# A change to a kernel

A Trainium2 kernel in raw Bass for eight cores. Each change is traced through the code before it is run; then its result is given, and at the end why.

## The inputs

From the reference program:

~~~python
D_MODEL = 1024
BATCH = 16
SEQ = 256
DEPTH = 4
DEC_BATCH = 8
DEC_SEQ = 1024
PAST_LEN = 256
GRID_W = 64
N_HEADS = 8
N_KV_HEADS = 2
HEAD_DIM = 64
GQA_GROUP = N_HEADS // N_KV_HEADS
ATTN_W = N_HEADS * HEAD_DIM
KV_W = N_KV_HEADS * HEAD_DIM
POOL_WINDOWS = (2, 4, 8, 16)
N_POOL_GROUPS = 4
POOL_W = D_MODEL // 2
POOL_GROUP_W = POOL_W // N_POOL_GROUPS
MIX_W = ATTN_W + POOL_W
IN_W = ATTN_W + 2 * KV_W + POOL_W
D_FF = 2816
CONV_W = 3
WINDOW = 128
BLOCK = 128
ROPE_BASE = 10000.0
LN_EPS = 1e-5
DEEPNORM_ALPHA = (2 * DEPTH) ** 0.25
DEEPNORM_BETA = (8 * DEPTH) ** -0.25
ATTN_SCALE = HEAD_DIM ** -0.5
NEG_INF = -1e30
def setup_inputs(seed: int = 0) -> dict:
    key = jax.random.key(seed)
    ks = jax.random.split(key, 24)
    f32 = jnp.float32
    def nrm(k, shape, scale):
        return jax.random.normal(k, shape, f32) * scale
    x_prompt = nrm(ks[0], (BATCH, SEQ, D_MODEL), 1.0)
    x_sample = nrm(ks[1], (DEC_BATCH, DEC_SEQ, D_MODEL), 1.0)
    cache_k = nrm(ks[2], (DEC_BATCH, DEPTH, PAST_LEN, N_KV_HEADS, HEAD_DIM), 1.0)
    cache_v = nrm(ks[3], (DEC_BATCH, DEPTH, PAST_LEN, N_KV_HEADS, HEAD_DIM), DEEPNORM_BETA)
    c = nrm(ks[4], (DEC_BATCH, D_MODEL), 1.0)
    c_ctx = nrm(ks[5], (D_MODEL,), 1.0)
    w_mod = nrm(ks[6], (DEPTH, D_MODEL, 6 * D_MODEL), 0.5 * D_MODEL ** -0.5)
    b_mod = nrm(ks[7], (DEPTH, 6 * D_MODEL), 0.01)
    cols = jnp.arange(IN_W)
    v_cols = (cols >= ATTN_W + KV_W) & (cols < ATTN_W + 2 * KV_W)
    w_in = nrm(ks[8], (DEPTH, D_MODEL, IN_W), D_MODEL ** -0.5) * jnp.where(v_cols, DEEPNORM_BETA, 1.0)
    attn_sink = nrm(ks[9], (DEPTH, N_HEADS), 0.5)
    w_pool = nrm(ks[10], (DEPTH, N_POOL_GROUPS, POOL_GROUP_W, POOL_GROUP_W), POOL_GROUP_W ** -0.5)
    pool_scale = 1.0 + nrm(ks[11], (DEPTH, POOL_W), 0.1)
    w_out = nrm(ks[12], (DEPTH, MIX_W, D_MODEL), DEEPNORM_BETA * MIX_W ** -0.5)
    ln1_g = 1.0 + nrm(ks[13], (DEPTH, D_MODEL), 0.05)
    ln1_b = nrm(ks[14], (DEPTH, D_MODEL), 0.02)
    w_up = nrm(ks[15], (DEPTH, D_MODEL, 2 * D_FF), D_MODEL ** -0.5)
    conv_w = jnp.array([0.0, 1.0, 0.0], f32)[None, :, None] + nrm(ks[16], (DEPTH, CONV_W, 2 * D_FF), 0.3)
    conv_b = nrm(ks[17], (DEPTH, 2 * D_FF), 0.02)
    w_down = nrm(ks[18], (DEPTH, D_FF, D_MODEL), DEEPNORM_BETA * D_FF ** -0.5)
    ln2_g = 1.0 + nrm(ks[19], (DEPTH, D_MODEL), 0.05)
    ln2_b = nrm(ks[20], (DEPTH, D_MODEL), 0.02)
    return {'x_prompt': x_prompt, 'x_sample': x_sample, 'cache_k': cache_k, 'cache_v': cache_v,
            'c': c, 'c_ctx': c_ctx, 'w_mod': w_mod, 'b_mod': b_mod, 'w_in': w_in,
            'attn_sink': attn_sink, 'w_pool': w_pool, 'pool_scale': pool_scale, 'w_out': w_out,
            'ln1_g': ln1_g, 'ln1_b': ln1_b, 'w_up': w_up, 'conv_w': conv_w, 'conv_b': conv_b,
            'w_down': w_down, 'ln2_g': ln2_g, 'ln2_b': ln2_b}
~~~

## The kernel

This version passes the check below. Parts that the changes do not touch are left out, as marked.

~~~python
from contextlib import ExitStack
import numpy as np
import concourse.bass as bass
import concourse.mybir as mybir
from concourse.bass_utils import run_bass_kernel_spmd
F32 = mybir.dt.float32
BF16 = mybir.dt.bfloat16
AF = mybir.ActivationFunctionType
ALU = mybir.AluOpType
DEPTH = 4
D = 1024
NTOK = 1536
ALPHA = (2 * DEPTH) ** 0.25
EPSP = 1e-5 / (ALPHA * ALPHA)
# ... lines 15 to 17 left out
HALF_PAIRS = (14, 8)
V_BMOD = 0
V_PSC = 192
V_LN1G = 208
V_LN1B = 240
V_LN2G = 272
V_LN2B = 304
V_CW = 336
V_CB = 864
V_COND = 1040
V_ROWS = 1152
K_A1, K_B1, K_G1P, K_G2P, K_A2, K_B2, K_OP1, K_OP2 = range(8)
# ... lines 30 to 35 left out
    def up(self, key, by=1):
        self.n += by
        self.at[key] = self.n
        return self.h, by
class Dry:
    def then_inc(self, h, by):
        return self
    def matmul(self, *a, **k):
        return self
# ... lines 45 to 51 left out
    def wait_ge(self, sem, key):
        if not self.real:
            return
        v = sem.at[key]
        if v > self.met.get(sem.name, 0):
            self.met[sem.name] = v
            self.op.wait_ge(sem.h, v)
def seg(name):
    return (0, 512, 2, 256, 0) if name == 'P' else (512, 1024, 1, 1024, 1)
def skewed(units, nst, reverse=True):
# ... lines 62 to 68 left out
class Plan:
    def __init__(self):
        self.fills = []
        self.at = {}
# ... lines 73 to 78 stand in the diff
        for pc in range(4):
            self.fill(('mod', 0, pc), pinned)
        self.x0 = [self.slot() for _ in range(9 + 12)]
        self.mods = {}
        for pc in range(4):
            self.mods[0, pc] = self.slot()
            self.used(('mod', 0, pc))
# ... lines 86 to 92 stand in the diff
            prev[i] = key
        self.pool = [x for _, x in sorted(todo, key=lambda x: x[0])]
    def used(self, *keys):
        self.pos += 1
        for key in keys:
            self.done[key] = self.pos
    def fill(self, key, pinned):
        while True:
            i = self.ringn % NS
            self.ringn += 1
            if i not in pinned:
                break
        self.at[key] = i
        self.fills.append((key, i))
        return i
    def slot(self):
# ... lines 109 to 123 stand in the diff
                self.fill(('mod', 0, c), pinned)
# ... lines 125 to 134 stand in the diff
        units, acc = [], 0
        qb = [(b * 256 + q * 128, [('P', b * 2 + kb, None) for kb in range(2)]) for b in range(2) for q in range(2)]
        for i in range(8):
# ... lines 138 to 142 left out
        for q0, kbl in qb:
            for kvh in range(2):
                groups = [kbl[g:g + 2] for g in range(0, len(kbl), 2)]
                for gi, grp in enumerate(groups):
                    units.append((q0, kvh, grp, gi == 0, gi == len(groups) - 1, acc % 4))
                acc += 1
# ... lines 149 to 175 stand in the diff
                    for dc in (2 * dcp, 2 * dcp + 1):
                        for sg in 'PS':
                            up.append((hf, 'down', dc, dcp, sg, self.slot()))
                            self.used(('dn1', l, dcp))
                if l + 1 < DEPTH:
# ... lines 181 to 186 left out
        while l + 1 < DEPTH and npc < 12:
            self.fill(('mod', l + 1, npc), pinned)
            self.mods[l + 1, npc] = self.slot()
            up.append((1, 'mod', npc))
            self.done['mod', l + 1, npc] = self.pos
            npc += 1
# ... lines 193 to 200 stand in the diff
    x_in = dt("x_in", [NTOK, D], F32, kind="ExternalInput").ap()
    ck = dt("ck", [DEPTH, 256, 128], F32, kind="ExternalInput").ap()
    cv = dt("cv", [DEPTH, 256, 128], F32, kind="ExternalInput").ap()
    vecpack = dt("vecpack", [V_ROWS, 128], F32, kind="ExternalInput").ap()
    sink_d = dt("sink", [DEPTH, 8], F32, kind="ExternalInput").ap()
# ... lines 206 to 220 left out
    plan = Plan()
    st = ExitStack()
    with st:
        def sb(n, s, d):
            return st.enter_context(nc.sbuf_tensor(n, s, d))
        xT = sb("xT", [128, 8, NTOK], F32)
        hT = sb("hT", [128, 8, NTOK], BF16)
        vecs = sb("vecs", [128, V_ROWS], F32)
# ... lines 229 to 231 left out
        ident32 = sb("ident32", [128, 128], F32)
        identb = sb("identb", [128, 128], BF16)
        ones = sb("ones", [128, 128], BF16)
# ... lines 235 to 241 left out
        sinkL = [sb("sinkL%d" % i, [33, 128], BF16) for i in range(2)]
        scT = sb("scT", [128, 8, 2], BF16)
        modsT = [sb("modsT%d" % i, [128, 2, 48], F32) for i in range(2)]
        coef = sb("coef", [128, 2, 12, 2, 8], F32)
        ring = [sb("ring%d" % i, [128, 4096], BF16) for i in range(NS)]
# ... lines 247 to 252 stand in the diff
        U = sb("U", [128, UW], F32)
        ps = st.enter_context(nc.psum_tensor("ps", [128, 8, 512], F32))
        cur = [0]
# ... lines 256 to 265 left out
        qT = carve(3072, BF16, (4, NTOK))
# ... lines 267 to 269 left out
        kcT = carve(128, BF16)
        vcb = carve(256, BF16, (2, 256))
        p32 = carve(1040, F32)
        sA = carve(1040, F32)
        sB = carve(1040, F32)
        dTt = [carve(512, BF16) for _ in range(2)]
# ... lines 276 to 282 stand in the diff
        mT = carve(14 * 768, BF16, (14, NTOK))
        taS = [carve(1024, F32) for _ in range(2)]
# ... lines 285 to 291 stand in the diff
                 'ring0', 'ring1', 'ring2', 'ring3', 'ring4', 'wpool0', 'wpool1', 'cache', 'snk', 'kvo', 'yo0', 'yo1',
                 'sinkx', 'sinkd', 'vones', 'kctr', 'kcT', 'vcb', 'proj', 'evict', 'rot', 'rope', 'win', 'pads', 'poolmm',
                 'poolT', 'score', 'prob', 'pv', 'rcpd', 'rcpa', 'attn', 'outmm', 'resid', 'ysq', 'stat', 'mean',
                 'var', 'rstd', 'sub', 'norm', 'hA', 'hD', 'xaff', 'upmm', 'tap1', 'conv', 'silu', 'gated', 'downmm',
# ... lines 296 to 316 left out
        def cf(par, kind, cond, c):
            return coef[:, par, kind, cond, c:c + 1]
        def vcol(c):
            return vecs[:, c:c + 1]
        def rw(key, a=8):
# ... lines 322 to 324 left out
        def wd2(l, dq):
            return ring[plan.at['dn2', l, dq]][:, 0:8 * 512].rearrange("p (a b) -> p a b", a=8)
        def ring_free(key):
            kind, l = key[0], key[1]
# ... lines 329 to 337 stand in the diff
                return S.outmm, (l, 1, 2, 3 if key[2] == 0 else 7)
            if kind == 'up':
                return S.upmm, (l, key[2] + 1, 'S', 'g')
# ... lines 341 to 343 left out
        def sync_program(e):
            e.op.dma_start(ident32[:], ident_d).then_inc(*S.const.up(0, 16))
# ... lines 346 to 356 left out
            for l in range(DEPTH):
# ... lines 358 to 360 left out
                e.op.dma_start(cstage[:, 0, :, :], ck[l].rearrange("(b p) d -> p b d", p=128)).then_inc(*S.cache.up((l, 'k'), 16))
                e.op.dma_start(cstage[:, 1, :, :], cv[l].rearrange("(b p) d -> p b d", p=128)).then_inc(*S.cache.up(l, 16))
                e.op.dma_start(sink8[:], sink_d[l:l + 1, :]).then_inc(*S.snk.up(l, 16))
                e.wait_ge(S.evict, (l, 'kvp', 0, 'P'))
                for b in range(2):
                    e.op.dma_start(nk_out[b, l].rearrange("(k p) d -> p k d", p=128), kvst[:, 2 * b:2 * b + 2, 0:128]).then_inc(*S.kvo.up((l, b, 'k'), 16))
                    e.op.dma_start(nv_out[b, l].rearrange("(k p) d -> p k d", p=128), kvst[:, 2 * b:2 * b + 2, 128:256]).then_inc(*S.kvo.up((l, b), 16))
# ... lines 368 to 373 left out
        def gpsimd_program(e):
            e.op.dma_start(identb[:], ident_d).then_inc(*S.constb.up(0, 16))
            e.op.dma_start(maskb[:].rearrange("p a b -> p (a b)"), masks_d).then_inc(*S.constb.up('all', 16))
            def load(key, i, prev):
# ... lines 378 to 385 left out
                if kind == 'mod':
                    pc = key[2]
# ... lines 388 to 402 left out
                elif kind == 'up':
                    jA = key[2]
                    e.op.dma_start(rw(key)[:, :, 0:256], w_up[l, :, jA * 128:(jA + 2) * 128].rearrange("(k p) n -> p k n", p=128)).then_inc(*full.up(key, 16))
                    e.op.dma_start(rw(key)[:, :, 256:512], w_up[l, :, 2816 + jA * 128:2816 + (jA + 2) * 128].rearrange("(k p) n -> p k n", p=128)).then_inc(*full.up(key, 16))
# ... lines 407 to 409 left out
                else:
                    dq = key[2]
                    e.op.dma_start(wd2(l, dq), w_down[l, 14 * 128:22 * 128, dq * 512:(dq + 1) * 512].rearrange("(k p) n -> p k n", p=128)).then_inc(*full.up(key, 16))
            def gate(l, j, sg):
                c0, n, _, _, _ = seg(sg)
                ta, tg = gate_buffers(j, sg)
                e.wait_ge(S.silu, (l, j, sg))
                e.wait_ge(S.conv, (l, j, sg, 'a', 2))
# ... lines 418 to 426 stand in the diff
            held = {b: () for b in range(8)}
            def claim(banks, *freed):
                for b in banks:
                    for sem, key in held[b]:
                        e.wait_ge(sem, key)
                    held[b] = freed
            def two(s):
                return (2 * s, 2 * s + 1)
            def ringed(key):
                e.wait_ge(ringsem[plan.at[key]], key)
            def mods(l, pc):
# ... lines 438 to 445 left out
                m.then_inc(*S.modmm.up((l, pc)))
# ... lines 447 to 452 left out
            def hrhs(k, a, b):
                return hT[:, k, a:b]
            def h_ready(l, sg):
                if l == 0:
# ... lines 457 to 478 stand in the diff
                        elif kind == 'k':
                            claim(two(s), (S.evict, (l, 'k', 0, sg)))
                            ringed(('wkv', l))
                            feat(s, sg, [wkv[:, kk, 0:128] for kk in range(8)], hrhs).then_inc(*S.proj.up((l, 'k', 0, sg)))
                        elif kind == 'p':
                            claim(two(s), (S.evict, (l, 'p', c, sg)))
                            ringed(('wpp', l))
                            feat(s, sg, [wpp[:, kk, c * 128:(c + 1) * 128] for kk in range(8)], hrhs).then_inc(*S.proj.up((l, 'p', c, sg)))
                        elif kind == 'vs':
# ... lines 488 to 493 left out
                            m.then_inc(*S.proj.up((l, 'vs', 0, 'S')))
                        else:
# ... lines 496 to 501 left out
                            m.then_inc(*S.proj.up((l, 'kvp', 0, 'P')))
                    elif k == 3 and kind == 'p':
# ... lines 504 to 506 left out
                        e.wait_ge(S.win, (l, c, sg, 'd'))
# ... lines 508 to 510 left out
                    elif k == 3:
                        claim(two(s), (S.rope, (l, kind, c, 1, 1)))
                        e.wait_ge(S.const, 'all')
                        e.wait_ge(S.evict, (l, kind, c, 'S'))
# ... lines 515 to 517 left out
            def stage_b(l):
                e.wait_ge(S.constb, 'all')
                for k, n, (un, (q0, kvh, grp, first, last, acc)) in plan.B[l]:
                    h0 = kvh * 64
                    sl = 2 + un % 2
# ... lines 523 to 529 stand in the diff
                            for c in range(4):
                                e.wait_ge(S.rope, (l, 'q', c, 1, 2))
                            e.wait_ge(S.rope, (l, 'k', 0, 1, 2))
                            e.wait_ge(S.kcT, l)
# ... lines 534 to 540 left out
                    elif k == 1 and kind != 'mod':
                        if first:
# ... lines 543 to 545 left out
                            e.wait_ge(S.evict, (l, 'kvp', 0, 'P') if q0 < 512 else (l, 'vs', 0, 'S'))
# ... lines 547 to 553 left out
            def proj_ln(l, which, lhs, nk, rhs, ready):
                n = 0
                for tb in range(3):
                    c0 = tb * 512
                    sb0 = 0 if tb % 2 == 0 else 2
# ... lines 559 to 580 left out
            def store(tb):
                for tbk in range(4 * tb, 4 * tb + 4):
                    s = 2 + tbk % 2
                    claim(two(s), (S.outcp, tbk))
                    e.wait_ge(S.xaff, (DEPTH - 1, 2, tb, 7))
# ... lines 586 to 588 left out
            def stage_c(l):
                def ready(tb, dc):
# ... lines 591 to 594 left out
                    last = 384 if tb == 0 else (512 + 384 if tb == 1 else 1408)
                    e.wait_ge(S.attn, (l, last, 1))
# ... lines 597 to 599 left out
            def stage_u(l):
                for item in plan.U[l]:
                    if item[1] == 'mod':
                        mods(l + 1, item[2])
                    elif item[1] == 'tile':
                        _, _, j, jA, jm, sg, (s, s2) = item
                        jj = j - jA
                        wu = rw(('up', l, jA))
                        la = [wu[:, k, jj * 128:(jj + 1) * 128] for k in range(8)]
# ... lines 609 to 616 stand in the diff
                                m = e.op.matmul(ps[:, 2 * s, :], la[k], hT[:, k, 0:512], k == 0, k == 7)
                            m.then_inc(*S.upmm.up((l, j, sg, 'a')))
                            claim((2 * s + 1,), (S.conv, (l, j, sg, 'g', 2)))
# ... lines 620 to 627 left out
                    else:
# ... lines 629 to 631 left out
                        e.wait_ge(S.gated, (l, 13, sg))
# ... lines 633 to 635 left out
            def stage_d(l):
                def ready(tb, dc):
                    ringed(('dn2', l, dc // 4))
                    e.wait_ge(S.gated, (l, 21, 'P' if tb == 0 else 'S'))
# ... lines 640 to 643 left out
            for t in range(9):
# ... lines 645 to 647 left out
                e.op.transpose(ps[:, 2 * s, 0:128], xs[t % 2][:, 0:128], ident32[:]).then_inc(*S.intr.up(('v', t)))
# ... lines 649 to 655 left out
            e.wait_ge(S.ones, 'all')
# ... lines 657 to 664 left out
        def scalar_program(e):
            def stage_a(l):
                e.wait_ge(S.snk, l)
# ... lines 668 to 678 stand in the diff
                    elif k == 1 and kind != 'mod':
                        s = slot[kind, c, sg]
                        e.wait_ge(S.proj, (l, kind, c, sg))
                        if kind in 'qk' and sg == 'S':
                            if (l, kind, c) != (l, 'k', 0):
                                e.wait_ge(S.rope, (l, 'k', 0, 1, 2) if c == 0 else (l, 'q', c - 1, 1, 2))
# ... lines 685 to 691 stand in the diff
                            c0, n, nseq, L, _ = seg(sg)
                            e.wait_ge(S.pads, (l, c, sg))
                            LP = L + 16
                            e.op.copy(p32[:, 0:nseq * LP].rearrange("p (a b) -> p a b", a=nseq)[:, :, 8:8 + L],
                                   flat(s)[:, 0:n].rearrange("p (a b) -> p a b", a=nseq)).then_inc(*S.evict.up((l, kind, c, sg)))
                        elif kind == 'vs':
                            pv8 = flat(s).rearrange("p (a b) -> p a b", a=8)
                            e.wait_ge(S.vones, (l, 0))
                            e.op.copy(Vb[:, 4:12, 0:64], pv8[:, :, 0:64])
# ... lines 701 to 707 stand in the diff
                    elif kind == 'p':
                        c0, n, _, _, _ = seg(sg)
# ... lines 710 to 715 stand in the diff
                        sl = 2 + un % 2
                        e.wait_ge(S.score, (l, un))
                        if un >= 3:
                            e.wait_ge(S.pv, (l, un - 3))
                        e.op.activation(PT[un % 3][:, 0:ng, :], ps[:, 2 * sl:2 * sl + ng, :], AF.Exp, scale=SCALE).then_inc(*S.prob.up((l, un)))
                    elif k == 3 and last and kvh == 1:
# ... lines 722 to 724 left out
                        e.op.activation(rcp[1][0:64, :], ps[0:64, acc, :], AF.Ln).then_inc(*S.rcpa.up((l, q0, 'ln')))
                        e.wait_ge(S.rcpa, (l, q0, 'ln'))
                        e.op.activation(rcp[1][0:64, :], rcp[1][0:64, :], AF.Exp, scale=-1.0).then_inc(*S.rcpa.up((l, q0)))
            def head(l, which, tb):
                sb0 = 0 if tb % 2 == 0 else 2
                e.wait_ge(S.stat, (l, which, tb, 7))
                if tb:
# ... lines 732 to 757 stand in the diff
                    for dc in range(8):
                        xv = xT[:, dc, tb * 512:(tb + 1) * 512]
                        e.wait_ge(S.resid, (l, which, tb, dc))
# ... lines 761 to 765 left out
                        e.op.activation(ysq[dc % 2][:], xv, AF.Square).then_inc(*S.ysq.up((l, which, tb, dc)))
# ... lines 767 to 777 left out
            def store(tb):
                for tbk in range(4 * tb, 4 * tb + 4):
# ... lines 780 to 782 left out
                    e.op.copy(taS[tbk % 2], flat(2 + tbk % 2)).then_inc(*S.outcp.up(tbk))
            def stage_u(l):
                def silu(j, sg):
                    n = seg(sg)[1]
# ... lines 787 to 793 stand in the diff
                        silu(*late)
                        late = None
                    if item[1] != 'tile':
                        continue
# ... lines 798 to 806 stand in the diff
                    if sg == 'S':
                        silu(*late)
                    e.wait_ge(S.upmm, (l, j, sg, 'g'))
                    e.op.activation(tg[:, 0:n], ps[:, 2 * s + 1, :] if sg == 'P' else flat(s2), AF.Identity,
                                    bias=vcol(V_CB + l * 44 + 22 + j), scale=vcol(V_CW + (l * 3 + 1) * 44 + 22 + j)).then_inc(*S.tap1.up((l, j, sg, 'g')))
# ... lines 812 to 815 left out
            for t in range(9):
                e.wait_ge(S.intr, ('v', t))
                e.op.copy(vecs[:, t * 128:(t + 1) * 128], ps[:, 2 * plan.x0[t], 0:128]).then_inc(*S.vecs.up(t))
            e.wait_ge(S.vecs, 8)
            for c in range(2):
                e.op.activation(scT[:, :, c], vecs[:, V_COND + 8 * c:V_COND + 8 * c + 8], AF.Silu).then_inc(*S.scT.up(c))
            for tb in range(12):
                e.wait_ge(S.intr, ('x', tb))
                e.op.copy(xT[:, :, tb * 128:(tb + 1) * 128], flat(plan.x0[9 + tb]).rearrange("p (c t) -> p c t", c=8)).then_inc(*S.xin.up(tb))
            e.wait_ge(S.coef, 'start')
            e.wait_ge(S.xin, 11)
            for sg in 'PS':
                c0, n, _, _, cond = seg(sg)
                for c in range(8):
                    e.op.activation(hT[:, c, c0:c0 + n], xT[:, c, c0:c0 + n], AF.Identity, bias=cf(0, K_B1, cond, c), scale=cf(0, K_A1, cond, c)).then_inc(*S.h0.up(sg if c == 7 else (sg, c)))
# ... lines 831 to 836 left out
        def vector_program(e):
            def mods(l, pc):
# ... lines 839 to 862 left out
                    e.op.tensor_tensor(coef[:, par, K_B2, c, :], coef[:, par, K_B2, c, :], modsT[par][:, c, 24:32], ALU.add).then_inc(*S.coef.up(('mid', l) if c else ('m0', l)))
            def coef_next(l):
# ... lines 865 to 868 left out
                for c in range(2):
                    e.op.tensor_scalar(coef[:, par, K_OP1, c, :], modsT[par][:, c, 8:16], 1.0, None, ALU.add).then_inc(*S.coef.up(('o1', l, c)))
                    e.wait_ge(S.coef, ('o1', l, c))
                    e.op.tensor_tensor(coef[:, par, K_A1, c, :], coef[:, par, K_OP1, c, :], g2, ALU.mult)
                    e.op.tensor_tensor(coef[:, par, K_B1, c, :], coef[:, par, K_OP1, c, :], b2, ALU.mult).then_inc(*S.coef.up(('b1', l, c)))
                    e.wait_ge(S.coef, ('b1', l, c))
                    e.op.tensor_tensor(coef[:, par, K_B1, c, :], coef[:, par, K_B1, c, :], modsT[par][:, c, 0:8], ALU.add).then_inc(*S.coef.up(('next', l) if c else ('n0', l)))
            def rope(l, kind, c, s):
                dst = kT[:, 512:1536] if kind == 'k' else qT[:, c, 512:1536]
                e.wait_ge(S.const, 'all')
                e.wait_ge(S.evict, (l, kind, c, 'S'))
                e.wait_ge(S.rot, (l, kind, c))
                for h in range(2):
# ... lines 882 to 884 left out
                    e.op.tensor_tensor(t1, q32[h], ropeC[:, cs], ALU.mult).then_inc(*S.rope.up((l, kind, c, h, 0)))
                    e.wait_ge(S.rope, (l, kind, c, h, 0))
                    e.op.tensor_tensor(q32[h], ps[:, 2 * s + h, :], ropeS[:, cs], ALU.mult).then_inc(*S.rope.up((l, kind, c, h, 1)))
                    e.wait_ge(S.rope, (l, kind, c, h, 1))
                    e.op.tensor_tensor(dst[:, cs], t1, q32[h], ALU.add).then_inc(*S.rope.up((l, kind, c, h, 2)))
            def window(l, g, sg):
# ... lines 891 to 895 left out
                    return buf[:, 0:nseq * LP].rearrange("p (a b) -> p a b", a=nseq)[:, :, lo:hi]
                e.wait_ge(S.evict, (l, 'p', g, sg))
                e.wait_ge(S.const, 'all')
# ... lines 899 to 906 stand in the diff
                lo, hi, sh = 1, LP, 1
                for _ in range(g):
                    e.wait_ge(S.win, (l, g, sg, step))
                    step += 1
                    e.op.tensor_tensor(pv(dst, lo + sh, hi - sh), pv(src, lo + 2 * sh, hi), pv(src, lo, hi - 2 * sh), ALU.add).then_inc(*S.win.up((l, g, sg, step)))
# ... lines 912 to 916 left out
                e.wait_ge(S.win, (l, g, sg, step))
                e.op.tensor_tensor(pv(src, 8, 8 + hw), pv(src, 8, 8 + hw), ev[:, :, 0:hw], ALU.mult).then_inc(*S.win.up((l, g, sg, 'e0')))
                e.wait_ge(S.win, (l, g, sg, 'e0'))
                if hw > 1:
                    ev2 = ecf[:, eb + 16:eb + 16 + nseq * 8].rearrange("p (a b) -> p a b", a=nseq)
                    e.op.tensor_tensor(pv(src, 8 + L - hw + 1, 8 + L), pv(src, 8 + L - hw + 1, 8 + L), ev2[:, :, 0:hw - 1], ALU.mult).then_inc(*S.win.up((l, g, sg, 'e1')))
                    e.wait_ge(S.win, (l, g, sg, 'e1'))
# ... lines 924 to 926 left out
                e.op.scalar_tensor_tensor(dTt[di][:, 0:n].rearrange("p (a b) -> p a b", a=nseq), pv(src, 8, 8 + L), 1.0 / w, pv(p32, 8, 8 + L), ALU.mult, ALU.subtract).then_inc(*S.win.up((l, g, sg, 'd')))
            def pads(l, g, sg, prev):
# ... lines 929 to 931 left out
                if prev:
                    e.wait_ge(S.win, prev)
                e.op.memset(pv[:, :, 0:8], 0.0)
                e.op.memset(pv[:, :, LP - 8:LP], 0.0).then_inc(*S.pads.up((l, g, sg)))
            def stage_a(l):
# ... lines 937 to 945 left out
                e.wait_ge(S.ones, 'all')
# ... lines 947 to 950 left out
                e.wait_ge(S.cache, l)
                e.op.tensor_copy(vcb[:, :, 0:64], cstage[:, 1, :, 0:64])
                e.op.tensor_copy(vcb[:, :, 192:256], cstage[:, 1, :, 64:128]).then_inc(*S.vcb.up(l))
                prev = None
# ... lines 955 to 960 stand in the diff
                        prev = (l, c, sg, 'd')
                    elif k == 3 and kind in 'qk':
                        rope(l, kind, c, s)
            def stage_b(l):
                for k, n, (un, (q0, kvh, grp, first, last, acc)) in plan.B[l]:
                    if k == 3 and last:
                        h0 = kvh * 64
                        s0 = 64 - h0
                        if kvh == 0:
# ... lines 970 to 972 left out
                            e.op.reciprocal(rcp[0][s0:s0 + 64, :], ps[s0:s0 + 64, acc, :]).then_inc(*S.rcpd.up((l, q0)))
                            e.wait_ge(S.rcpd, (l, q0))
                        else:
                            e.wait_ge(S.rcpa, (l, q0))
                        e.op.tensor_tensor(hT[h0:h0 + 64, 0:4, q0:q0 + 128], ps[h0:h0 + 64, acc, :].rearrange("p (a b) -> p a b", a=4),
                                        rcp[kvh][s0:s0 + 64, :].rearrange("p (a b) -> p a b", a=4), ALU.mult).then_inc(*S.attn.up((l, q0, kvh)))
# ... lines 979 to 1001 stand in the diff
                if which == 2 and l + 1 < DEPTH:
                    e.wait_ge(S.coef, ('next', l))
                for tb in range(3):
                    cond = 0 if tb == 0 else 1
                    for dc in range(8):
                        xv = xT[:, dc, tb * 512:(tb + 1) * 512]
                        e.wait_ge(S.outmm, (l, which, tb, dc))
                        if which == 2:
                            e.wait_ge(S.half, (l, dc, 'P' if tb == 0 else 'S'))
                        elif l:
                            e.wait_ge(S.xaff, (l - 1, 2, tb, dc))
                        else:
# ... lines 1014 to 1023 stand in the diff
                for item in plan.U[l]:
                    if item[1] == 'mod':
                        mods(l + 1, item[2])
                    elif item[1] == 'tile':
# ... lines 1028 to 1034 left out
                        for ag, src, buf, ch in srcs:
# ... lines 1036 to 1039 left out
                            e.op.scalar_tensor_tensor(tv[:, :, 1:L], sv[:, :, 0:L - 1], vcol(cw), tv[:, :, 1:L], ALU.mult, ALU.add).then_inc(*S.conv.up((l, j, sg, ag, 1)))
                            e.wait_ge(S.conv, (l, j, sg, ag, 1))
                            e.op.scalar_tensor_tensor(tv[:, :, 0:L - 1], sv[:, :, 1:L], vcol(cw + 88), tv[:, :, 0:L - 1], ALU.mult, ALU.add).then_inc(*S.conv.up((l, j, sg, ag, 2)))
                    else:
                        _, _, dc, dcp, sg, s = item
                        c0, n, _, _, cond = seg(sg)
                        e.wait_ge(S.downmm, (l, dc, sg))
                        for tb in ((0,) if sg == 'P' else (1, 2)):
                            e.wait_ge(S.xaff, (l, 1, tb, dc))
                        xv = xT[:, dc, c0:c0 + n]
                        e.op.scalar_tensor_tensor(xv, flat(s)[:, 0:n], cf(l % 2, K_G2P, cond, dc), xv, ALU.mult, ALU.add).then_inc(*S.half.up((l, dc, sg)))
# ... lines 1051 to 1056 stand in the diff
            e.wait_ge(S.ones, ('z', 1))
            for kvh in range(2):
                e.op.memset(sinkL[kvh][:, (1 - kvh) * 64:(2 - kvh) * 64], 1.0).then_inc(*S.ones.up('all' if kvh else ('o', 0)))
            for pc in range(4):
# ... lines 1061 to 1091 left out
def _constants():
# ... lines 1093 to 1098 left out
    S = np.zeros((128, 1024), np.float32)
    for p in range(128):
        d = p % 64
        pos = row if d < 32 else col
# ... lines 1103 to 1105 left out
        S[p] = np.sin(ang)
# ... lines 1107 to 1134 left out
    C, S, R, ident, masks, ecf = _constants()
# ... lines 1136 to 1177 left out
~~~

## The check

Each version is built for the chip and then run in the instruction-level simulator with its race detector on. The run must end, and the outputs must be finite and agree with the reference within bounds. A version can fail by a data race, a semaphore race, a deadlock, NaN or inf, wrong values, a read of memory that it has not written, or a refusal by the build. The simulator fills memory that was never written with NaN and refuses most reads of bytes that still belong to an earlier tile.

## Change 1, to the kernel above

~~~diff
--- before.py
+++ after.py
@@ -73,6 +73,7 @@
         self.pos = 0
         self.done = {}
         self.gates = []
+        self.affines = []
         self.ringn = 0
         self.slotn = 0
         pinned = set()
@@ -86,7 +87,7 @@
         self.A, self.kc, self.B, self.U = [], [], [], []
         for l in range(DEPTH):
             self.layer(l, pinned)
-        todo = [(p, ('gate', g)) for p, g in self.gates]
+        todo = [(p, ('gate', g)) for p, g in self.gates] + [(p, ('affine', a)) for p, a in self.affines]
         prev = {}
         for n, (key, i) in enumerate(self.fills):
             todo.append((self.done[prev[i]] + 0.6 if i in prev else -1, ('load', (key, i, prev.get(i)))))
@@ -109,15 +110,14 @@
         self.slotn += 1
         return (self.slotn - 1) % 4
     def layer(self, l, pinned):
-        self.kc.append(self.slot())
         pin = {self.fill((n, l), pinned) for n in ('wq', 'wkv', 'wpp')}
         pinned |= pin
-        units = [('k', 0, 'S'), ('p', 0, 'S'), ('q', 0, 'S'), ('p', 0, 'P'), ('q', 1, 'S'), ('p', 1, 'S'), ('q', 2, 'S'),
-                 ('p', 1, 'P'), ('q', 3, 'S'), ('p', 2, 'S'), ('q', 0, 'P'), ('p', 2, 'P'), ('q', 1, 'P'), ('p', 3, 'S'),
-                 ('q', 2, 'P'), ('p', 3, 'P'), ('q', 3, 'P'), ('k', 0, 'P'), ('vs', 0, 'S'), ('kvp', 0, 'P')]
+        units = [('q', 0, 'P'), ('q', 1, 'P'), ('k', 0, 'P'), ('kvp', 0, 'P'), ('k', 0, 'S'), ('kc', 0, ''),
+                 ('p', 0, 'S'), ('q', 0, 'S'), ('p', 0, 'P'), ('q', 1, 'S'), ('p', 1, 'S'), ('q', 2, 'S'),
+                 ('p', 1, 'P'), ('q', 3, 'S'), ('p', 2, 'S'), ('p', 2, 'P'), ('p', 3, 'S'), ('p', 3, 'P'), ('vs', 0, 'S')]
         if l == 0:
             for i, pc in enumerate(range(4, 12)):
-                units.insert(3 + 2 * i, ('mod', pc, ''))
+                units.insert(6 + 2 * i, ('mod', pc, ''))
         seq = []
         for k, n, (kind, c, sg) in skewed(units, 4):
             if k == 0 and kind == 'mod':
@@ -125,10 +125,13 @@
                 self.mods[0, c] = self.slot()
                 self.used(('mod', 0, c))
                 seq.append((kind, c, sg, 0, None))
+            elif k == 0 and kind == 'kc':
+                self.kc.append(self.slot())
+                seq.append((kind, c, sg, 0, None))
             elif k == 0 or (k == 3 and (kind == 'p' or (kind in 'qk' and sg == 'S'))):
                 seq.append((kind, c, sg, k, self.slot()))
-                self.used(*((n, l) for n, u in (('wq', ('q', 3, 'P')), ('wpp', ('p', 3, 'P')), ('wkv', ('kvp', 0, 'P'))) if k == 0 and u == (kind, c, sg)))
-            elif k == 1 and kind != 'mod':
+                self.used(*((n, l) for n, u in (('wq', ('q', 3, 'S')), ('wpp', ('p', 3, 'P')), ('wkv', ('vs', 0, 'S'))) if k == 0 and u == (kind, c, sg)))
+            elif k == 1 and kind not in ('mod', 'kc'):
                 seq.append((kind, c, sg, k, None))
         self.A.append(seq)
         pinned -= pin
@@ -149,27 +152,30 @@
         self.B.append(skewed(list(enumerate(units)), 4, reverse=False))
         for h in range(2):
             self.fill(('wo', l, h), pinned)
-        for h in range(2):
-            self.used(('wo', l, h))
+        self.layer_norm(l, 1, [('wo', l, h) for h in range(2)])
         up, npc, j0 = [], 0, 0
         for hf in range(2):
-            for jp in range(HALF_PAIRS[hf] // 2):
-                jA = j0 + 2 * jp
-                self.fill(('up', l, jA), pinned)
-                for j in (jA, jA + 1):
-                    sl = (self.slot(), None)
-                    up.append((hf, 'tile', j, jA, j - j0, 'P', sl))
-                    self.used()
-                    self.gates.append((self.pos + 1.5, (l, j, 'P')))
-                    up.append((hf, 'tile', j, jA, j - j0, 'S', (self.slot(), self.slot())))
-                    self.used(('up', l, jA))
-                    self.gates.append((self.pos + 1.5, (l, j, 'S')))
-                if l + 1 < DEPTH and npc < 12:
-                    self.fill(('mod', l + 1, npc), pinned)
-                    self.mods[l + 1, npc] = self.slot()
-                    up.append((hf, 'mod', npc))
-                    self.done['mod', l + 1, npc] = self.pos
-                    npc += 1
+            first = 2 if hf == 0 else 1
+            groups = [list(range(first))] + [[jp] for jp in range(first, HALF_PAIRS[hf] // 2)]
+            for group in groups:
+                for jp in group:
+                    self.fill(('up', l, j0 + 2 * jp), pinned)
+                order = [(jp, i, sg) for jp in group for i in range(2) for sg in 'PS']
+                if len(group) > 1:
+                    order = sorted(order, key=lambda x: x[2])
+                for jp, i, sg in order:
+                    jA = j0 + 2 * jp
+                    j = jA + i
+                    up.append((hf, 'tile', j, jA, j - j0, sg, (self.slot(), None) if sg == 'P' else (self.slot(), self.slot())))
+                    self.used(*([('up', l, jA)] if (i, sg) == (1, 'S') else []))
+                    self.gates.append((self.pos + 1.5, (l, j, sg)))
+                for jp in group:
+                    if l + 1 < DEPTH and npc < 12:
+                        self.fill(('mod', l + 1, npc), pinned)
+                        self.mods[l + 1, npc] = self.slot()
+                        up.append((hf, 'mod', npc))
+                        self.done['mod', l + 1, npc] = self.pos
+                        npc += 1
             if hf == 0:
                 for dcp in range(4):
                     self.fill(('dn1', l, dcp), pinned)
@@ -193,8 +199,17 @@
         for dq in range(2):
             self.fill(('dn2', l, dq), pinned)
         self.U.append(up)
-        for dq in range(2):
-            self.used(('dn2', l, dq))
+        self.layer_norm(l, 2, [('dn2', l, dq) for dq in range(2)])
+    def layer_norm(self, l, which, keys):
+        self.pos += 2
+        for tb in range(3):
+            if tb == 2:
+                for key in keys:
+                    self.used(key)
+            for c in range(8):
+                if tb < 2:
+                    self.used()
+                self.affines.append((self.pos + (0.1 if tb < 2 else 0.7), (l, which, tb, c)))
 def build_program():
     nc = bass.Bass("TRN2", target_bir_lowering=False)
     dt = nc.dram_tensor
@@ -247,6 +262,7 @@
         wpool = [sb("wpool%d" % i, [128, 4, 128], BF16) for i in range(2)]
         lnm = sb("lnm", [128, 512], F32)
         lnq = sb("lnq", [128, 512], F32)
+        epst = sb("epst", [128, 1], F32)
         ybf = [sb("ybf%d" % i, [128, 512], BF16) for i in range(2)]
         ysq = [sb("ysq%d" % i, [128, 512], BF16) for i in range(2)]
         UW = 16128
@@ -276,7 +292,7 @@
         q32 = [carve(512, F32) for _ in range(2)]
         t1 = carve(512, F32)
         PT = [carve(512, BF16, (2, 512)) for _ in range(3)]
-        kvst = sA[:, 0:1024].rearrange("p (a b) -> p a b", a=4)
+        kvst = U[:, cur[0] - 1536:cur[0] - 512].rearrange("p (a b) -> p a b", a=4)
         cstage = sB[:, 0:512].rearrange("p (a b c) -> p a b c", a=2, b=2)
         rcp = [lnm, lnq]
         cur[0] = 0
@@ -285,7 +301,13 @@
         tgS = [carve(1024, F32) for _ in range(2)]
         taP, tgP = carve(512, F32), carve(512, F32)
         def gate_buffers(j, sg):
-            return (taP, tgP) if sg == 'P' else (taS[j % 2], tgS[j % 2])
+            if sg == 'P' and j not in (1, 3):
+                return taP, tgP
+            return taS[j % 2], tgS[j % 2]
+        def gated_before(j, sg):
+            if sg == 'P':
+                return (None if j < 2 else j - 2 if j < 5 else j - 1), 'P'
+            return (None, 'S') if j == 0 else (3, 'P') if j == 1 else (j - 2, 'S')
         cur[0] = 0
         xs = [carve(1024, F32) for _ in range(2)]
         names = ('const', 'constb', 'ones', 'xs0', 'xs1', 'intr', 'vecs', 'xin', 'scT', 'modmm', 'mods', 'coef', 'h0',
@@ -329,9 +351,9 @@
             if kind == 'mod':
                 return S.modmm, (l, key[2])
             if kind == 'wq':
-                return S.proj, (l, 'q', 3, 'P')
+                return S.proj, (l, 'q', 3, 'S')
             if kind == 'wkv':
-                return S.proj, (l, 'kvp', 0, 'P')
+                return S.proj, (l, 'vs', 0, 'S')
             if kind == 'wpp':
                 return S.proj, (l, 'p', 3, 'P')
             if kind == 'wo':
@@ -418,9 +440,19 @@
                 if j >= 14:
                     e.wait_ge(S.downmm, (l, 7, sg))
                 e.op.tensor_tensor(mT[:, j if j < 14 else j - 14, c0:c0 + n], ta[:, 0:n], tg[:, 0:n], ALU.mult).then_inc(*S.gated.up((l, j, sg)))
+            def affine(l, which, tb, c):
+                g, b = (V_LN1G, V_LN1B) if which == 1 else (V_LN2G, V_LN2B)
+                xv = xT[:, c, tb * 512:(tb + 1) * 512]
+                e.wait_ge(S.vecs, 8)
+                e.wait_ge(S.norm, (l, which, tb, c))
+                if not (which == 2 and l == DEPTH - 1):
+                    e.wait_ge(S.hA, (l, which, tb, c))
+                e.op.tensor_scalar(xv, xv, vcol(g + l * 8 + c), vcol(b + l * 8 + c), ALU.mult, ALU.add).then_inc(*S.xaff.up((l, which, tb, c)))
             for what, args in plan.pool:
                 if what == 'load':
                     load(*args)
+                elif what == 'affine':
+                    affine(*args)
                 else:
                     gate(*args)
         def tensor_program(e):
@@ -457,22 +489,29 @@
                     e.wait_ge(S.h0, sg)
                 else:
                     for tb in ((0,) if sg == 'P' else (1, 2)):
-                        e.wait_ge(S.hA, (l - 1, 2, tb, 6))
-                        e.wait_ge(S.hD, (l - 1, 2, tb, 7))
+                        e.wait_ge(S.hA, (l - 1, 2, tb, 7))
             def stage_a(l):
-                s = plan.kc[l]
-                claim(two(s), (S.kcT, l))
-                e.wait_ge(S.cache, l)
-                for b in range(2):
-                    m = e.op.transpose(ps[:, 2 * s, b * 128:(b + 1) * 128], cstage[:, 0, b, :], ident32[:])
-                m.then_inc(*S.kctr.up(l))
                 wq, wkv, wpp = rw(('wq', l)), rw(('wkv', l)), rw(('wpp', l))
                 for kind, c, sg, k, s in plan.A[l]:
                     if kind == 'mod':
                         mods(0, c)
+                    elif kind == 'kc':
+                        s = plan.kc[l]
+                        claim(two(s), (S.kcT, l))
+                        e.wait_ge(S.cache, l)
+                        for b in range(2):
+                            m = e.op.transpose(ps[:, 2 * s, b * 128:(b + 1) * 128], cstage[:, 0, b, :], ident32[:])
+                        m.then_inc(*S.kctr.up(l))
                     elif k == 0:
                         h_ready(l, sg)
-                        if kind == 'q':
+                        if kind == 'q' and sg == 'P':
+                            claim(two(s), (S.evict, (l, 'q', c, sg)))
+                            ringed(('wq', l))
+                            for b in range(2):
+                                for kk in range(8):
+                                    m = e.op.matmul(ps[:, 2 * s + b, :], wq[:, kk, (2 * c + b) * 128:(2 * c + b + 1) * 128], hT[:, kk, 0:512], kk == 0, kk == 7)
+                            m.then_inc(*S.proj.up((l, 'q', c, sg)))
+                        elif kind == 'q':
                             claim(two(s), (S.evict, (l, 'q', c, sg)))
                             ringed(('wq', l))
                             feat(s, sg, [wq[:, kk, c * 128:(c + 1) * 128] for kk in range(8)], hrhs).then_inc(*S.proj.up((l, 'q', c, sg)))
@@ -523,7 +562,7 @@
                     if k == 0:
                         claim(tuple(2 * sl + j for j in range(len(grp))), (S.prob, (l, un)))
                         if q0 < 512:
-                            for c in range(4):
+                            for c in range(2):
                                 e.wait_ge(S.evict, (l, 'q', c, 'P'))
                             e.wait_ge(S.evict, (l, 'k', 0, 'P'))
                         else:
@@ -609,8 +648,7 @@
                         lg = [wu[:, k, 256 + jj * 128:256 + (jj + 1) * 128] for k in range(8)]
                         ringed(('up', l, jA))
                         for tb in ((0,) if sg == 'P' else (1, 2)):
-                            e.wait_ge(S.hA, (l, 1, tb, 6))
-                            e.wait_ge(S.hD, (l, 1, tb, 7))
+                            e.wait_ge(S.hA, (l, 1, tb, 7))
                         if sg == 'P':
                             claim((2 * s,), (S.conv, (l, j, sg, 'a', 2)))
                             for k in range(8):
@@ -668,11 +706,13 @@
                 if l:
                     e.wait_ge(S.sinkd, (l - 1, 'l8'))
                 e.op.activation(sinkf8[:], sink8[:], AF.Exp).then_inc(*S.sinkx.up(l))
-                e.wait_ge(S.kctr, l)
-                e.op.copy(kcT, ps[:, 2 * plan.kc[l], 0:256]).then_inc(*S.kcT.up(l))
                 slot = {}
                 for kind, c, sg, k, s in plan.A[l]:
                     if kind == 'mod':
+                        continue
+                    if kind == 'kc':
+                        e.wait_ge(S.kctr, l)
+                        e.op.copy(kcT, ps[:, 2 * plan.kc[l], 0:256]).then_inc(*S.kcT.up(l))
                         continue
                     if k == 0:
                         slot[kind, c, sg] = s
@@ -685,7 +725,7 @@
                             e.op.copy(q32[0], ps[:, 2 * s, :])
                             e.op.copy(q32[1], ps[:, 2 * s + 1, :]).then_inc(*S.evict.up((l, kind, c, sg)))
                         elif kind == 'q':
-                            e.op.copy(qT[:, c, 0:512], ps[:, 2 * s, :]).then_inc(*S.evict.up((l, kind, c, sg)))
+                            e.op.copy(qT[:, 2 * c:2 * c + 2, 0:512], ps[:, 2 * s:2 * s + 2, :]).then_inc(*S.evict.up((l, kind, c, sg)))
                         elif kind == 'k':
                             e.op.copy(kT[:, 0:512], ps[:, 2 * s, :]).then_inc(*S.evict.up((l, kind, c, sg)))
                         elif kind == 'p':
@@ -701,7 +741,6 @@
                             e.op.copy(Vb[:, 4:12, 192:256], pv8[:, :, 64:128]).then_inc(*S.evict.up((l, kind, c, sg)))
                         else:
                             pv4 = flat(s).rearrange("p (a b) -> p a b", a=4)
-                            e.wait_ge(S.win, (l, 3, 'P', 'd'))
                             e.op.copy(kvst, pv4)
                             e.op.copy(Vb[:, 0:4, 0:64], pv4[:, :, 128:192])
                             e.op.copy(Vb[:, 0:4, 192:256], pv4[:, :, 192:256]).then_inc(*S.evict.up((l, kind, c, sg)))
@@ -710,6 +749,7 @@
                         e.wait_ge(S.poolmm, (l, c, sg))
                         e.op.activation(poolT[:, c, c0:c0 + n], flat(s)[:, 0:n], AF.Identity, scale=vcol(V_PSC + l * 4 + c)).then_inc(*S.poolT.up((l, c, sg)))
             def stage_b(l):
+                e.wait_ge(S.kvo, (l, 1))
                 for k, n, (un, (q0, kvh, grp, first, last, acc)) in plan.B[l]:
                     if k == 1:
                         ng = len(grp)
@@ -732,26 +772,22 @@
                     e.wait_ge(S.norm, (l, which, tb - 1, 7))
                 elif which == 1:
                     e.wait_ge(S.attn, (l, 1408, 1))
-                e.op.activation(lnm[:], ps[:, sb0, :], AF.Identity, scale=1.0 / D).then_inc(*S.mean.up((l, which, tb)))
-                e.wait_ge(S.var, (l, which, tb, 'eps'))
-                e.op.activation(lnq[:], lnq[:], AF.Ln).then_inc(*S.rstd.up((l, which, tb, 'ln')))
+                e.op.activation(lnm[:], ps[:, sb0, :], AF.Identity, scale=1.0 / D).then_inc(*S.mean.up((l, which, tb, 'm')))
+                e.op.activation(lnq[:], ps[:, sb0, :], AF.Square, scale=1.0 / D).then_inc(*S.mean.up((l, which, tb)))
+                e.wait_ge(S.ones, 'eps')
+                e.wait_ge(S.var, (l, which, tb))
+                e.op.activation(lnq[:], lnq[:], AF.Ln, bias=epst[:]).then_inc(*S.rstd.up((l, which, tb, 'ln')))
                 e.wait_ge(S.rstd, (l, which, tb, 'ln'))
                 e.op.activation(lnq[:], lnq[:], AF.Exp, scale=-0.5).then_inc(*S.rstd.up((l, which, tb)))
             def tail(l, which, tb, c):
                 cond = 0 if tb == 0 else 1
-                xv = xT[:, c, tb * 512:(tb + 1) * 512]
-                last = which == 2 and l == DEPTH - 1
-                if which == 1:
-                    g, b, kA, kB, cpar = V_LN1G + l * 8, V_LN1B + l * 8, K_A2, K_B2, l % 2
-                else:
-                    g, b, kA, kB, cpar = V_LN2G + l * 8, V_LN2B + l * 8, K_A1, K_B1, (l + 1) % 2
+                if which == 2 and l == DEPTH - 1:
+                    return
+                kA, kB, cpar = (K_A2, K_B2, l % 2) if which == 1 else (K_A1, K_B1, (l + 1) % 2)
                 e.wait_ge(S.norm, (l, which, tb, c))
-                if not last and c % 2 == 0:
-                    e.wait_ge(S.coef, ('mid', l) if which == 1 else ('next', l))
-                    e.op.activation(hT[:, c, tb * 512:(tb + 1) * 512], xv, AF.Identity, bias=cf(cpar, kB, cond, c), scale=cf(cpar, kA, cond, c)).then_inc(*S.hA.up((l, which, tb, c)))
-                if not last and c % 2 == 1:
-                    e.wait_ge(S.hD, (l, which, tb, c))
-                e.op.activation(xv, xv, AF.Identity, bias=vcol(b + c), scale=vcol(g + c)).then_inc(*S.xaff.up((l, which, tb, c)))
+                e.wait_ge(S.coef, ('mid', l) if which == 1 else ('next', l))
+                e.op.activation(hT[:, c, tb * 512:(tb + 1) * 512], xT[:, c, tb * 512:(tb + 1) * 512], AF.Identity,
+                                bias=cf(cpar, kB, cond, c), scale=cf(cpar, kA, cond, c)).then_inc(*S.hA.up((l, which, tb, c)))
             def proj_ln(l, which):
                 last = which == 2 and l == DEPTH - 1
                 for tb in range(3):
@@ -787,7 +823,6 @@
                     tg = gate_buffers(j, sg)[1]
                     e.wait_ge(S.conv, (l, j, sg, 'g', 2))
                     e.op.activation(tg[:, 0:n], tg[:, 0:n], AF.Silu).then_inc(*S.silu.up((l, j, sg)))
-                e.wait_ge(S.kvo, (l, 1))
                 late = None
                 for item in plan.U[l]:
                     if item[1] == 'down' and late:
@@ -798,9 +833,9 @@
                     _, _, j, jA, jm, sg, (s, s2) = item
                     n = seg(sg)[1]
                     ta, tg = gate_buffers(j, sg)
-                    before = j - 1 if sg == 'P' else j - 2
-                    if before >= 0:
-                        e.wait_ge(S.gated, (l, before, sg))
+                    before, kind = gated_before(j, sg)
+                    if before is not None:
+                        e.wait_ge(S.gated, (l, before, kind))
                     e.wait_ge(S.upmm, (l, j, sg, 'a'))
                     e.op.activation(ta[:, 0:n], ps[:, 2 * s, :] if sg == 'P' else flat(s), AF.Identity,
                                     bias=vcol(V_CB + l * 44 + j), scale=vcol(V_CW + (l * 3 + 1) * 44 + j)).then_inc(*S.tap1.up((l, j, sg, 'a')))
@@ -899,8 +934,6 @@
                 if g == 0 and sg == 'S':
                     e.wait_ge(S.vcb, l)
                     e.wait_ge(S.kctr, l)
-                    if l:
-                        e.wait_ge(S.kvo, (l - 1, 1))
                 e.op.tensor_tensor(pv(sA, 1, LP), pv(p32, 1, LP), pv(p32, 0, LP - 1), ALU.add).then_inc(*S.win.up((l, g, sg, 0)))
                 step = 0
                 src, dst = sA, sB
@@ -955,6 +988,8 @@
                 for kind, c, sg, k, s in plan.A[l]:
                     if kind == 'mod':
                         mods(0, c)
+                    elif kind == 'kc':
+                        continue
                     elif k == 1 and kind == 'p':
                         pads(l, c, sg, prev)
                         window(l, c, sg)
@@ -979,23 +1014,23 @@
             def head(l, which, tb):
                 sb0 = 0 if tb % 2 == 0 else 2
                 e.wait_ge(S.mean, (l, which, tb))
-                e.op.tensor_tensor(lnq[:], lnm[:], lnm[:], ALU.mult).then_inc(*S.var.up((l, which, tb, 'm2')))
-                e.wait_ge(S.var, (l, which, tb, 'm2'))
                 e.op.scalar_tensor_tensor(lnq[:], ps[:, sb0 + 1, :], 1.0 / D, lnq[:], ALU.mult, ALU.subtract).then_inc(*S.var.up((l, which, tb)))
-                e.wait_ge(S.var, (l, which, tb))
-                e.op.tensor_scalar(lnq[:], lnq[:], EPSP, None, ALU.add).then_inc(*S.var.up((l, which, tb, 'eps')))
-            def tail(l, which, tb, c):
-                cond = 0 if tb == 0 else 1
+            def centre(l, which, tb, c):
                 xv = xT[:, c, tb * 512:(tb + 1) * 512]
-                kA, kB, cpar = (K_A2, K_B2, l % 2) if which == 1 else (K_A1, K_B1, (l + 1) % 2)
                 e.wait_ge(S.ysq, (l, which, tb, c))
                 e.op.tensor_tensor(xv, xv, lnm[:], ALU.subtract).then_inc(*S.sub.up((l, which, tb, c)))
+            def normalise(l, which, tb, c):
+                xv = xT[:, c, tb * 512:(tb + 1) * 512]
                 e.wait_ge(S.rstd, (l, which, tb))
                 e.wait_ge(S.sub, (l, which, tb, c))
                 e.op.tensor_tensor(xv, xv, lnq[:], ALU.mult).then_inc(*S.norm.up((l, which, tb, c)))
-                if not (which == 2 and l == DEPTH - 1) and c % 2 == 1:
-                    e.wait_ge(S.norm, (l, which, tb, c))
-                    e.op.tensor_scalar(hT[:, c, tb * 512:(tb + 1) * 512], xv, cf(cpar, kA, cond, c), cf(cpar, kB, cond, c), ALU.mult, ALU.add).then_inc(*S.hD.up((l, which, tb, c)))
+            def tail(l, which, tb, c):
+                if c == 0:
+                    head(l, which, tb)
+                    centre(l, which, tb, 0)
+                if c < 7:
+                    centre(l, which, tb, c + 1)
+                normalise(l, which, tb, c)
             def proj_ln(l, which):
                 par = l % 2
                 e.wait_ge(S.coef, ('mid', l))
@@ -1014,10 +1049,7 @@
                             e.wait_ge(S.h0, 'S')
                         e.op.scalar_tensor_tensor(xv, ps[:, 4 + (tb * 8 + dc) % 4, :], cf(par, K_G1P if which == 1 else K_G2P, cond, dc), xv, ALU.mult, ALU.add).then_inc(*S.resid.up((l, which, tb, dc)))
                         if tb:
-                            if dc == 0:
-                                head(l, which, tb - 1)
                             tail(l, which, tb - 1, dc)
-                head(l, which, 2)
                 for c in range(8):
                     tail(l, which, 2, c)
             def stage_u(l):
@@ -1051,6 +1083,7 @@
                 if l + 1 < DEPTH:
                     coef_next(l)
             e.op.memset(ones[:], 1.0).then_inc(*S.ones.up(0))
+            e.op.memset(epst[:], EPSP).then_inc(*S.ones.up('eps'))
             e.op.memset(sinkhl[:], 0.0).then_inc(*S.ones.up(1))
             for kvh in range(2):
                 e.op.memset(sinkL[kvh][:], 0.0).then_inc(*S.ones.up(('z', kvh)))
~~~

### Trace

1. The diff in order.
 - Plan: an `affines` list joins `todo`.
 - Stage A units are reordered: q P in pairs (two banks), kvp fourth, `kc` a unit. Last uses of wq and wkv move.
 - Stage U: the first two up pairs run as P0..P3, S0..S3.
 - `layer_norm` gives positions to Pool affines.
 - `epst` is new; `kvst` moves from `sA` to U at `cur[0] - 1536`.
 - `gate_buffers`/`gated_before` change.
 - Pool does `xaff`; `ring_free`, `h_ready` and up waits change; hD goes.
 - Scalar: qT pair evict, kcT move, the `win` wait of kvp dropped, a kvo wait at stage B, Square and Ln bias in head, hA for all eight chunks.
 - Vector: the kvo wait is dropped, head is shorter, and centre runs one chunk ahead.

2. `kvst`. It stands after three PT carves of 512 words each, so it covers exactly PT[0] and PT[1]. Writer: the scalar kvp copy. Reader: the kvo DMA, after `evict (l,'kvp',0,'P')`. Next writer: the stage B Exp into PT, after `e.wait_ge(S.kvo, (l, 1))`. In stage U the same bytes fall near tgS[1]/taP/tgP; those come after stage B. The next layer's kvp copy needs `proj`, which follows stage D on the PE queue; that stage waited for `gated (l,21,'P')` and `'S'`. So the last Pool reads are done. With `kvst` out of `sA`, the dropped kvo and `win` waits protect nothing of `kvst`.

3. Stage A order. q P: banks 2s and 2s+1 take heads pair 2c, 2c+1; the copy reads `ps[:, 2 * s:2 * s + 2, :]` into `qT[:, 2 * c:2 * c + 2, 0:512]`, both [128,2,512]. c is 0 and 1, and stage B waits for those two. k S still precedes q0 S, so the q32 waits on rope keep their order. `kc` takes its slot at k == 0, in the order in which PE claims it; freed by kcT. The first window's `kctr` wait is met since kc precedes p0 S. Last uses: wq at ('q',3,'S'), wkv at ('vs',0,'S'); `ring_free` names the same keys.

4. Does kvp lose another guard? The vs branch has `e.wait_ge(S.vones, (l, 0))` before it writes Vb; the kvp branch has none. Before, vs preceded kvp on scalar, and the `win` wait stood there too. Now kvp writes `Vb[:, 0:4, 0:64]` and `[192:256]` with no printed wait on the Vector memset. Scalar writes only columns 0:64 and 192:256, and vcb is filled in the same two column ranges, so the ones would belong at 64:192. If the memset covers just those columns, the bytes are disjoint. The memset lines are left out, so its extent cannot be settled. For the PE read of the ones: PE has already waited on `win (l,c,sg,'d')`, issued by Vector after the start of stage A, if the memset stands there. This stays the open point.

5. Stage U buffers. P0 taP, P1 taS[1], P2 taP, P3 taS[1], S0 taS[0], S1 taS[1], S2 taS[0], S3 taS[1], P4 taP. `gated_before`: P2→P0, P3→P1, P4→P2, P5→P4, S1→(3,'P'), S2→S0, S3→S1. Each names the previous user. Middle and last: P14→P13, S21→S19.

6. Can this order deadlock? S0 does silu(P3) through `if sg == 'S': silu(*late)`, before S1 waits for gated P3. For P tiles the silu of `late` is in lines left out; the old P-after-S order needed it there too, and the same code would serve P1 (silu P0) before P2 waits for gated P0. Slots: P0..P3 take 0..3, S0 0 and 1, S1 2 and 3. With P0 at position 1 of the group, the load that reuses up0's ring slot sits at 6.6 and needs upmm S1, which needs conv P2 and P3; P3's tap needs gated P1 at 3.5. S3 needs conv S1, whose tap needs gated P3 at 5.5, before the load at 8.6. mod0 takes slot 0 after S2, whose tap needs gated S0 at 6.5. No cycle.

7. Pool affines. The last gate is at p + 1.5; the first affine at p + 3.1. For tb 0 and 1 they go at successive positions; the wo/dn2 keys get their positions afterwards, and tb 2 affines come at +0.7, after the reloads at +0.6. Those reloads wait only for `outmm (l,1,2,..)` or its LN2 counterpart, which needs no affine of tb 2. An affine needs norm and hA; those need coef, whose mod loads are at positions already passed. No cycle.

8. xT ordering. Affine waits for `norm` and, except in the last LN, `hA`, so the scalar read is done. Later writers wait: half waits `xaff (l,1,tb,dc)`, resid waits `xaff (l-1,2,tb,dc)`, store waits c = 7. The operands are SBUF fp32 with [128,1] scalars; the Trainium skill's GPSIMD page bars only PSUM there, and none is used.

9. LN head. Scalar writes lnm, then lnq = (sum/D)², inc `mean`. Vector computes E[x²] − lnq in place from one PSUM tensor, inc `var`. Scalar does Ln with bias EPSP, then Exp(−0.5). `epst` is memset and `ones 'eps'` waited on. Overwrite of lnm/lnq for tb+1 waits `norm (.., tb, 7)`, after the last centre and normalise. Key `mean (l,which,tb)` fires after Square, the second read of bank sb0, so a claim on that key remains good.

10. Vector tail. c = 0: head, centre 0, centre 1, normalise 0; c = 6 centres 7; c = 7 only normalises. Each centre waits ysq, each normalise rstd and sub. Centre at tb−1 needs ysq of tb−1, issued by scalar before. hD has no increments left; its printed waits on PE and scalar are gone, and every hT chunk comes from scalar under hA 7.

11. Weighing: ring, gate, PSUM and LN traces close. The riskiest new access is the early kvp write into Vb without a `vones` wait; it closes through the disjoint columns 0:64 and 192:256 if the ones sit only in 64:192. Were the memset wider, a data race would be the first failure. The forecast is a pass, with that reservation.

Verdict before the run: it passes the check (chance of passing: 66 in 100).

### Result

The version passed the check. It also gave the right result on a Trainium2 chip.

## Why change 1 passed

A near version deadlocked:

~~~text
DeadlockException: Deadlock detected!
simulate(): machine quiescent with 5 timeline(s) still parked — deadlock:
  Core 0: PE waits for DVE, DVE waits for PE.
  Core 0: PE is stuck at I-533 (EventSemaphore, just before kernel.py:547): s_win (Sem135) is 0 and must be >= 3. DVE I-16828 (TensorTensor, kernel.py:936) would add 1, but comes 1 instruction after I-16827, where DVE is stuck; 167 more instructions would add to it.
  Core 0: DVE is stuck at I-16827 (EventSemaphore, just before kernel.py:936): s_kctr (Sem128) is 0 and must be >= 1. PE I-619 (Matmult, kernel.py:502) would add 1, but comes 86 instructions after I-533, where PE is stuck; 3 more instructions would add to it.
[cut]
~~~

From that version to this one:

~~~diff
--- before.py
+++ after.py
@@ -113,10 +113,10 @@
         pin = {self.fill((n, l), pinned) for n in ('wq', 'wkv', 'wpp')}
         pinned |= pin
-        units = [('q', 0, 'P'), ('q', 1, 'P'), ('k', 0, 'P'), ('kvp', 0, 'P'),
-                 ('k', 0, 'S'), ('p', 0, 'S'), ('q', 0, 'S'), ('p', 0, 'P'), ('kc', 0, ''), ('q', 1, 'S'), ('p', 1, 'S'), ('q', 2, 'S'),
+        units = [('q', 0, 'P'), ('q', 1, 'P'), ('k', 0, 'P'), ('kvp', 0, 'P'), ('k', 0, 'S'), ('kc', 0, ''),
+                 ('p', 0, 'S'), ('q', 0, 'S'), ('p', 0, 'P'), ('q', 1, 'S'), ('p', 1, 'S'), ('q', 2, 'S'),
                  ('p', 1, 'P'), ('q', 3, 'S'), ('p', 2, 'S'), ('p', 2, 'P'), ('p', 3, 'S'), ('p', 3, 'P'), ('vs', 0, 'S')]
         if l == 0:
             for i, pc in enumerate(range(4, 12)):
-                units.insert(5 + 2 * i, ('mod', pc, ''))
+                units.insert(6 + 2 * i, ('mod', pc, ''))
         seq = []
         for k, n, (kind, c, sg) in skewed(units, 4):
@@ -202,4 +202,5 @@
         self.layer_norm(l, 2, [('dn2', l, dq) for dq in range(2)])
     def layer_norm(self, l, which, keys):
+        self.pos += 2
         for tb in range(3):
             if tb == 2:
~~~

The change moves the `kc` transposes into the stage A queue, where they could easily break. On Vector the first window of a layer stops at `e.wait_ge(S.kctr, l)`. On PE the pooling step of that same unit stops at `e.wait_ge(S.win, (l, c, sg, 'd'))`. So the transposes must come before that step on PE, and the list puts `('kc', 0, '')` before `('p', 0, 'S')`. With the mods of layer 0 inserted, `kc` is unit 5 and p0 S is unit 7, whose k == 3 falls at step 10 (one unit a step; the body of `skewed` is left out).

The near version has p0 S at unit 6, k == 3 at step 9, and `kc` at unit 12. The message shows the cycle: PE at I-533 needs s_win at 3, which is increments 0, 'e0' and 'd' of window 0. Vector at I-16827 needs s_kctr from PE I-619, 86 instructions behind I-533.

`self.pos += 2` removes a second cycle (not run). Without it the first affine of the second norm sits at p + 1.1, ahead of the last gate at p + 1.5. Its `norm` needs the residual of block 1, whose matmuls wait for `gated (l, 21, 'S')` from that gate. The deciding rule comes from the code and the message: a queue cannot pass its own wait.

The trace in hindsight. The forecast was right. Step 3 decided it with "since kc precedes p0 S"; step 7 ruled out the second cycle with "first affine at p + 3.1", which recounts as 2 + 1 + 0.1. No step's conclusion tests as false. Step 6's slot numbers hold only when counted from P0: in layer 0, 65 slots are handed out before stage U, so P0 there takes slot 1, and the argument needs only the differences. Step 8 lists `store` among the later writers, though it appears to be a reader of xT; its wait on `xaff` is needed either way. Step 4 rested on left-out memset lines and closed only on an if; the result settles that no race is reported there, for these bytes. Step 11 called that access the riskiest, though the near run points to the place of `kc`. Step 2's place of the bytes in stage U is a guess, since carves are left out. Step 6 leans on left-out scalar lines for the silu of P tiles, and step 9 on left-out claims in `proj_ln`. The run bears out their outcomes.

To carry over. When work is moved into a skewed queue, find the first wait on the other engine that needs it, and check that the work stands ahead of the step on its own queue that waits for that engine. For queue positions given as numbers, check that work which waits on a gate's result sorts after that gate.
